# A change to a kernel

A Trainium2 kernel in raw Bass. Each change is traced through the code before it is run; then its result is given, and at the end why.

## The inputs

From the reference program:

~~~python
D_MODEL = 1024
BATCH = 1
SEQ = 512
DEPTH = 1
CHUNK = 64
Q_BLOCK = 128
FOX_HEADS = 8
FOX_HEAD_DIM = 64
FOX_WIDTH = FOX_HEADS * FOX_HEAD_DIM
DIFF_HEADS = 4
DIFF_HEAD_DIM = 64
DIFF_V_DIM = 2 * DIFF_HEAD_DIM
DIFF_WIDTH = DIFF_HEADS * DIFF_V_DIM
N_BRANCH = 2
IN_COLS = 3 * FOX_WIDTH + FOX_HEADS + 3 * DIFF_WIDTH + N_BRANCH * D_MODEL
N_GROUPS = 4
EXPERTS_PER_GROUP = 8
N_EXPERTS = N_GROUPS * EXPERTS_PER_GROUP
TOP_K_EXPERT = 2
D_EXPERT = D_MODEL // 2
MOE_BLOCK = 128
EPS = 1e-6
MIX_WIDTH = D_MODEL
NSA_WIDTH = MIX_WIDTH // 2
NSA_HEAD_DIM = 64
NSA_HEADS = NSA_WIDTH // NSA_HEAD_DIM
NSA_KV_HEADS = 2
NSA_GROUP = NSA_HEADS // NSA_KV_HEADS
NSA_KV_WIDTH = NSA_KV_HEADS * NSA_HEAD_DIM
CMP_STRIDE = 16
CMP_BLOCK = 2 * CMP_STRIDE
CMP_HIDDEN = 4 * NSA_HEAD_DIM
SEL_BLOCK = 64
N_SELECT = 16
WINDOW = 512
FORCED_SCORE = 1.0e4
MLSTM_WIDTH = MIX_WIDTH - NSA_WIDTH
MLSTM_HEADS = 4
MLSTM_V_DIM = MLSTM_WIDTH // MLSTM_HEADS
MLSTM_QK_DIM = MLSTM_V_DIM // 2
def setup_inputs(seed=0):
    out = dict(first_inputs(seed))
    for name, value in second_inputs(seed + 1).items():
        if name != "x":
            out[name + "_2"] = value
    return out
def setup_inputs(seed=0):
    import zlib
    import numpy as np
    out = dict(_drawn_inputs(seed))
    spreads = {}
    factors = {'lam_q1': 8.0,
     'g_subln': 2.99,
     'b_group': 6.534,
     'b_expert': 4.48,
     'g_final': 3.643,
     'cmp_pos_k_2': 64.0,
     'cmp_pos_v_2': 7.589,
     'conv_b_2': 6.98,
     'mlstm_norm_2': 3.799,
     'mix_norm_post_2': 3.595,
     'xattn_norm_pre_2': 4.37,
     'mem_norm_2': 2.757,
     'xattn_norm_post_2': 16.22,
     'ffn_norm_pre_2': 12.398,
     'ffn_norm_post_2': 24.637}
    for name, (base, spread) in spreads.items():
        noise = np.random.default_rng([zlib.crc32(name.encode()), seed]).standard_normal(out[name].shape)
        drawn = base * np.exp(spread * noise) if base else spread * noise
        out[name] = __import__('jax').numpy.asarray(drawn.astype(out[name].dtype))
    for name, factor in factors.items():
        out[name] = (out[name] * factor).astype(out[name].dtype)
    return out
~~~

## The kernel

This version passes the check below. Parts that the changes do not touch are left out, as marked.

~~~python
from contextlib import ExitStack
from itertools import chain
import numpy as np
import concourse.bass as bass
from concourse import mybir
F32 = mybir.dt.float32
FR = mybir.dt.float32r
U32 = mybir.dt.uint32
ALU = mybir.AluOpType
ACT = mybir.ActivationFunctionType
AX = mybir.AxisListType.X
NEG = -1.0e30
# ... lines 13 to 81 left out
def build(nc, io):
    with ExitStack() as ctx:
        S = Signals(nc, ctx)
# ... lines 85 to 196 left out
        after = {n: moe_end + i for i, n in enumerate(("mk0", "nq", "cs", "mk1", "mqk", "ck", "wn", "mv", "cv"))}
# ... lines 198 to 444 left out
        def program(live):
# ... lines 446 to 610 left out
            def go(beats, n):
                for _ in range(n):
                    next(beats, None)
# ... lines 614 to 616 left out
            def share(total, n, s):
                return total * min(s + 1, n) // n - total * min(s, n) // n
# ... lines 619 to 1119 left out
            def diff_beats(s):
                return 3 if s < 2 else 2 if s == 2 else share(24, 15, s - 3)
            def diff_cells(u, m):
                return CELL[(2 * u + m) % 8]
            def pe_diff():
# ... lines 1125 to 1129 left out
                for part, u in steps(16, 2, 3, True):
                    if part == "beat":
                        go(beats, diff_beats(u))
# ... lines 1133 to 1155 left out
            def ve_diff():
# ... lines 1157 to 1159 left out
                for part, u in steps(16, 2, 3, True):
                    if part == "beat":
                        go(beats, diff_beats(u))
# ... lines 1163 to 1190 left out
            def se_diff():
                beats = beside_diff(se_lead, se_keep)
                for part, u in steps(16, 2, 3, True):
                    if part == "beat":
                        go(beats, diff_beats(u))
# ... lines 1196 to 1255 left out
            def fox_beats(s):
                return 2 if s == 0 else share(22, 18, s - 1)
# ... lines 1258 to 1281 left out
            def pe_fox():
# ... lines 1283 to 1287 left out
                for part, u in steps(16, 2, 3, True):
                    if part == "beat":
                        go(beats, fox_beats(u))
# ... lines 1291 to 1319 left out
            def ve_fox():
# ... lines 1321 to 1324 left out
                for part, u in steps(16, 2, 3, True):
                    if part == "beat":
                        tick()
                        go(beats, fox_beats(u))
# ... lines 1329 to 1358 left out
            def se_fox():
# ... lines 1360 to 1363 left out
                for part, u in steps(16, 2, 3, True):
                    if part == "beat":
                        go(beats, fox_beats(u))
# ... lines 1367 to 2118 left out
            def ve_experts():
                places_ = ve_extra_places()
                ve_first_rows(0)
                for b in range(33):
                    if b == 24:
                        go(places_, 1)
# ... lines 2125 to 2139 left out
                    if 4 <= b < 22:
                        go(places_, 2 if b < 6 else 1)
# ... lines 2142 to 2560 left out
                walk_F(ve_lead, "nq", 512, ve_keep("nq", lambda c: nq[:, c, :], scale=0.125))
                def windows(kv):
                    pa0 = PCOL[("pos_k", "pos_v")[kv]][0]
                    pos = par[:, pa0:pa0 + 16].rearrange("p (j o) -> p j o", o=1).broadcast_to([128, 16, 31])
                    for w in ve_at((f"two{kv}", 0), (f"two{kv}", 1)):
                        ve.wait_ge(*w)
                    for g in range(2):
                        src = bass.AP(T2[kv].tensor, T2[kv][:, g, :].offset, [T2[kv].ap[0], [1, 16], [8, 31]])
                        ve.tensor_tensor(XC4[kv][:, :, g, :], src, pos, ALU.add).then_inc(
                            *ve_done("windows", ("xc", kv, g)))
                ve_lead(cs0)
                two_evacs(ve, ve_at, ve_done, 0)
                ve_lead(cs1)
                key_evacs(ve, ve_at, ve_done, 0, 2, kS)
                windows(0)
                key_evacs(ve, ve_at, ve_done, 0, 4, kW)
                windows(1)
                ve_gate_rows()
                vstep(ve.tensor_copy(r_m, r_c), ("m row",))
                vstep(ve.memset(vC4, 0.0))
                value_evacs(ve, ve_at, ve_done, 0)
                ve_lead_to(jobs["mqk"][1])
                for kv in range(2):
                    for w in ve_at(("cmp2", kv)):
                        ve.wait_ge(*w)
                    ps = bank("cmp2", kv)
                    if kv == 0:
                        for g in range(2):
                            for r in range(2):
                                ve.tensor_copy(kCm[64 * r:64 * r + 64, g, 0:31], ps[0:64, 31 * g:31 * g + 31]).then_inc(
                                    *ve_done("vector copies", ("free", "cmp2", 0)))
                        S.close("ve", "nsa in")
                    else:
                        for i in range(4):
                            ve.tensor_copy(vC4[96 - 32 * i:127 - 32 * i, :, i, :], thirds(ps[0:31, 0:128], 2)).then_inc(
                                *ve_done("vector copies", ("compressed values",), ("free", "cmp2", 1)))
                for w in ve_at(("gat",)):
                    ve.wait_ge(*w)
                ve.tensor_copy(gat, thirds(bank("gat")[:, 0:96], 4)).then_inc(
                    *ve_done("vector copies", ("free", "gat")))
                for w in ve_at(("mcol",)):
                    ve.wait_ge(*w)
                ve.tensor_copy(turned_causal, bank("mcol")[:, 128:256]).then_inc(
                    *ve_done("vector copies", ("turned causal",)))
                ve.tensor_copy(mcol[:, 0, :, :], thirds(bank("mcol")[:, 0:16], 4)).then_inc(
                    *ve_done("vector copies", ("mcol0",), ("free", "mcol")))
            def se_project_nsa():
                for w in se_at(*S.ends("combine")):
                    se.wait_ge(*w)
                se_wall()
                walk_F(se_lead, "nq", 512, se_keep("nq", lambda c: nq[:, c, :], scale=0.125))
                se_lead(cs0)
                two_evacs(se, se_at, se_done, 1)
                se_lead(cs1)
                se_gate_rows()
                key_evacs(se, se_at, se_done, 1, 2, kS)
                key_evacs(se, se_at, se_done, 1, 4, kW)
                value_evacs(se, se_at, se_done, 1)
                se_lead_to(jobs["mqk"][0])
                for kv in range(2):
                    if kv:
                        se_lead_to(jobs["mqk"][1])
                    for m in range(2):
                        for w in se_at(("cmp", kv, m)):
                            se.wait_ge(*w)
                        se.activation(hc[kv][:, m, 0:62], bank("cmp", kv, m)[:, 0:62], ACT.Silu).then_inc(
                            *se_done("gates", ("hc", kv, m), ("free", "cmp", kv, m)))
                S.close("se", "nsa in")
                for w in se_at(("mcol",), ("mcol0",)):
                    se.wait_ge(*w)
                se.activation(mcol[:, 1, :, :], thirds(bank("mcol")[:, 16:32], 4), ACT.Exp).then_inc(
                    *se_done("powers", ("mcol1",), ("free", "mcol")))
            def se_conv(c):
                for w in se_at(("prod", "mqk", c), *([("conv", c - 1)] if c else [])):
                    se.wait_ge(*w)
                se.copy(cv[:, 3:515], bank("mqk", c)[:, :]).then_inc(
                    *se_done("scalar copies", ("cv", c), ("free", "mqk", c)))
            def se_conv_gate(c):
                for w in se_at(("conv", c)):
                    se.wait_ge(*w)
# ... lines 2641 to 2649 stand in the diff
                d = qk4[:, c, :]
                for w in ve_at(("cv", c)):
                    ve.wait_ge(*w)
                vstep(ve.tensor_scalar(d, cv[:, 0:512], w0[0], None, ALU.mult))
                def taps(a, b):
                    for k in range(a, b):
                        vstep(ve.scalar_tensor_tensor(d, cv[:, k:k + 512], w0[k], d, ALU.mult, ALU.add),
                              *([("conv", c)] if k == 3 else []))
                taps(1, 2)
                return lambda: taps(2, 4)
            def stack_rows(h):
                mine, other = slice(64 * (h % 2), 64 * (h % 2) + 64), slice(64 - 64 * (h % 2), 128 - 64 * (h % 2))
# ... lines 2662 to 2667 stand in the diff
                mine, other, k, q = stack_rows(h)
                for w in ve_at(("stack high", h), *([("stored", "m row")] if h == 3 else [])):
                    ve.wait_ge(*w)
                ve.tensor_tensor(STACK[h][2][mine, :], q, STACK[h][1][mine, :].bitcast(F32), ALU.subtract).then_inc(
                    *ve_done("stacks low", ("queries low", h)))
                ve.tensor_tensor(STACK[h][0][other, :], k, STACK[h][0][mine, :].bitcast(F32), ALU.subtract).then_inc(
                    *ve_done("stacks low", ("keys low", h)))
            def sp_stack(h):
                mine, other, _, _ = stack_rows(h)
                for w in sp_at(("queries low", h), *([("queries twice", h - 1)] if h else [])):
                    sp.wait_ge(*w)
                for k in (1, 2):
                    sp.dma_start(STACK[h][k][other, :].bitcast(F32), STACK[h][k][mine, :].bitcast(F32)).then_inc(
                        *sp_done("queries twice", ("queries twice", h), by=16))
            def nsa_beats(s):
                return 1 if s < 2 else int(s % 9 in (3, 5, 7, 8))
            def nsa_steps(order):
                n = len(NSA)
                for s in range(n + 3):
                    for part in order:
                        u = s - {"A": 0, "B": 0, "N": 1, "C": 2, "E": 3, "beat": 0}[part]
                        if part == "beat" or 0 <= u < n:
                            yield part, u
            def head_rows(k):
                return slice(64 * k, 64 * k + 64)
            def nsa_scores(u):
                p, i, br = NSA[u]
                buf = NSC[p % 2] if br == 0 else NSR[u % 4]
                return [buf[:, 128 * k:128 * k + 128] for k in range(2)] if br == 0 else \
                    [buf[:, 512 * k:512 * k + 128 * (i + 1)] for k in range(2)]
            def nsa_turns(u):
                p, i, br = NSA[u]
                if br == 0:
                    return [[(k, 0) for k in range(2)]]
                both_ = [[(k, 128 * j) for j in range(i + 1)] for k in range(2)]
                return both_ if i > 1 else [both_[0] + both_[1]]
            def pe_nsa():
                pool[0] = ATTENTION
                beats = chain(beats_F("mqk", H2, 8, banks=BESIDE), beats_C("mv", H2, BESIDE))
                for w in pe_at(*S.ends("nsa in")):
                    te.wait_ge(*w)
                for part, u in nsa_steps(("A", "C", "beat", "E")):
                    if part == "beat":
                        go(beats, nsa_beats(u))
                        continue
                    p, i, br = NSA[u]
                    g = p // 2
                    if part == "A":
                        ps = [take("ns", u, k) for k in range(2)]
                        for m in range(4) if br == 0 else (i,):
                            for k in range(2):
                                r = head_rows(k)
                                q = nq[r, p, 128 * m:128 * m + 128]
                                if br == 0:
                                    it = mm(ps[k][:, 96 - 32 * m:127 - 32 * m], q, kCm[r, g, 0:31], True, True)
                                else:
                                    it = mm(ps[k][:, 0:128 * (i + 1)], q, (kS, kW)[br - 1][r, g, 0:128 * (i + 1)], True,
                                            True)
                        it.then_inc(*pe_done("scores", ("ns", u)))
                    elif part == "C":
                        sc = nsa_scores(u)
                        for n, turns in enumerate(nsa_turns(u)):
                            ps = take("nt", u, n)
                            for w in pe_at(("norm", "nt", u)):
                                te.wait_ge(*w)
                            for m, (k, o) in enumerate(turns):
                                it = te.transpose(ps[:, 128 * m:128 * m + 128], sc[k][:, o:o + 128], ident)
                            it.then_inc(*pe_done("scores turned", ("turned", "nt", u, n)))
                    elif part == "E":
                        ps = take("no", p, hold=True) if br == 0 else bank("no", p)
                        for n in range(len(nsa_turns(u))):
                            for w in pe_at(("pt", "nt", u, n)):
                                te.wait_ge(*w)
                        pt = NPT[u % 2]
                        if br == 0:
                            for w in pe_at(("compressed values",)):
                                te.wait_ge(*w)
                            for m in range(4):
                                for k in range(2):
                                    it = mm(ps[head_rows(k), 128 * m:128 * m + 128], vC4[:, g, m, :],
                                            pt[:, 128 * k:128 * k + 128], m == 0, False)
                        else:
                            for j in range(i + 1):
                                for k in range(2):
                                    o = 128 * ((i + 1) * k + j)
                                    it = mm(ps[head_rows(k), 128 * i:128 * i + 128], (vS, vW)[br - 1][:, j, 64 * g:64 * g + 64],
                                            pt[:, o:o + 128], False, br == 2 and i == j == 3)
                        it.then_inc(*pe_done("values mixed", ("mixed", "nt", u)))
                        if br == 2 and i == 3:
                            give("no", p)
                go_on(beats)
                S.close("pe", "nsa")
            def ve_compressed(u, part):
                p, _, _ = NSA[u]
                heads = nsa_scores(u)
                sc = thirds(NSC[p % 2], 8)[:, :, 0:31]
                def of_groups(a):
                    return a.rearrange("p (k o) -> p k o", o=1).broadcast_to([128, 8, 31])
                if part == "B":
                    for k in range(2):
                        base = U[p % 2][:, k, 31:32]
                        tab = bass.AP(base.tensor, base.offset, [base.ap[0], [128, 4], [16, 31]])
                        step = ve.tensor_tensor(thirds(heads[k], 4)[:, :, 0:31],
                                                thirds(bank("ns", u, k)[:, 0:128], 4)[:, :, 0:31], tab, ALU.add)
                        if k:
                            vstep(step, ("free", "ns", u, 1))
                        else:
                            step.then_inc(*ve_done("scores biased", ("free", "ns", u, 0)))
                    vstep(ve.tensor_reduce(cmax, sc, AX, ALU.max))
                    ve.tensor_scalar(cmask, cmax, -1.0e29, None, ALU.is_ge)
                    ve.tensor_tensor(sc, sc, of_groups(cmax), ALU.subtract).then_inc(
                        *ve_done("maxima", ("max", "ns", u)))
                else:
                    vstep(ve.tensor_reduce(crec, sc, AX, ALU.add))
                    vstep(ve.reciprocal(crec, crec))
                    vstep(ve.tensor_tensor(crec, crec, cmask, ALU.mult))
                    base = gat[:, 0, 6 * p:6 * p + 1]
                    gates = bass.AP(base.tensor, base.offset, [base.ap[0], [3, 2], [24, 4]])
                    vstep(ve.tensor_tensor(thirds(crec, 2), thirds(crec, 2), gates, ALU.mult))
                    ve.tensor_tensor(sc, sc, of_groups(crec), ALU.mult).then_inc(
                        *ve_done("normalized", ("norm", "nt", u)))
            def ve_nsa():
                beats = beside(ve_lead, ("mqk", ve_conv, 4, 2), ("mv", ve_keep("mv", by_columns(mv)), 8, 1), at=2)
                for w in ve_at(*S.ends("nsa in")):
                    ve.wait_ge(*w)
                ve.memset(cv[:, 0:3], 0.0)
                for sc in NSC:
                    ve.memset(thirds(sc, 8)[:, :, 31:32], 0.0)
# ... lines 2796 to 2803 stand in the diff
                    if part == "B":
                        for w in ve_at(("ns", u), *([("U", p)] if br == 0 else []),
                                       *([("turned", "nt", u - 4, len(nsa_turns(u - 4)) - 1)] if u > 3 else [])):
                            ve.wait_ge(*w)
                        if br == 0:
                            ve_compressed(u, part)
                            continue
                        n = 128 * (i + 1)
                        for k in range(2):
                            ve.tensor_tensor_reduce(
                                out=sc[k], in0=bank("ns", u, k)[:, 0:n], in1=U[p % 2][:, k, 512 - n:512], scale=-1.0,
                                scalar=-NEG, op0=ALU.add, op1=ALU.min, accum_out=cell[:, 2 + k:3 + k]).then_inc(
                                *ve_done("maxima", ("free", "ns", u, k), *([("max", "ns", u)] if k else [])))
                    elif part == "N":
                        for w in ve_at(("exp", "ns", u)):
                            ve.wait_ge(*w)
                        if br == 0:
                            ve_compressed(u, part)
                            continue
                        vstep(ve.reciprocal(cell[:, 6:8], cell[:, 4:6]))
                        for k in range(2):
                            o = 3 * (2 * p + k) + br
                            it = ve.tensor_scalar(sc[k], sc[k], cell[:, 6 + k:7 + k], gat[:, 3 - i, o:o + 1], ALU.mult,
                                                  ALU.mult)
                        it.then_inc(*ve_done("normalized", ("norm", "nt", u)))
                    elif part == "E" and i == 3 and p % 2 == 0 and br == 2:
                        for w in ve_at(("mixed", "nt", u)):
                            ve.wait_ge(*w)
                        ve.tensor_copy(nq[:, p, :], bank("no", p)[:, :]).then_inc(
                            *ve_done("vector copies", ("nout", p), ("free", "no", p)))
                go_on(beats)
                S.close("ve", "nsa")
            def se_nsa():
                beats = beside(se_lead, ("mqk", se_conv, 4, 2), ("mv", se_values, 8, 1))
                for w in se_at(*S.ends("nsa in")):
                    se.wait_ge(*w)
# ... lines 2840 to 2847 stand in the diff
                    if part == "B":
                        for w in se_at(("max", "ns", u)):
                            se.wait_ge(*w)
                        if br == 0:
                            rows8 = thirds(NSC[p % 2], 8)[:, :, 0:31]
                            se.activation(rows8, rows8, ACT.Exp).then_inc(*se_done("powers", ("exp", "ns", u)))
                        else:
                            for k in range(2):
                                it = se.activation(sc[k], sc[k], ACT.Exp, bias=cell[:, 2 + k:3 + k], scale=-1.0,
                                                   accum_out=cell[:, 4 + k:5 + k])
                            it.then_inc(*se_done("powers", ("exp", "ns", u)))
                    elif part == "C":
                        at = 0
                        for n, turns in enumerate(nsa_turns(u)):
                            m = 128 * len(turns)
                            for w in se_at(("turned", "nt", u, n), *([("mixed", "nt", u - 2)] if u > 1 else [])):
                                se.wait_ge(*w)
                            se.copy(NPT[u % 2][:, at:at + m], bank("nt", u, n)[:, 0:m]).then_inc(
                                *se_done("turned copies", ("pt", "nt", u, n), ("free", "nt", u, n)))
                            at += m
                    elif part == "E" and i == 3 and p % 2 and br == 2:
                        for w in se_at(("mixed", "nt", u)):
                            se.wait_ge(*w)
                        se.copy(nq[:, p, :], bank("no", p)[:, :]).then_inc(
                            *se_done("scalar copies", ("nout", p), ("free", "no", p)))
                go_on(beats)
                S.close("se", "nsa")
            def sp_nsa():
                sp_used_jobs("mqk")
                for p in (2, 3):
                    for w in sp_at(("max", "ns", 9 * (p - 2) + 8)):
                        sp.wait_ge(*w)
                    sp.dma_start(U[p % 2], Usrc[p]).then_inc(*sp_done(f"position biases {p % 2}", ("U", p), by=16))
                sp_used_jobs("mv")
                for h in range(2):
                    sp_rows("m", (h,), m_kept, NB3[h][0], [("max", "ns", 26)])
                sp_stack(0)
            def sp_ml():
                for w in sp_at(*S.ends("nsa")):
                    sp.wait_ge(*w)
                sp_stack(1)
                for h in (2, 3):
                    sp_rows("m", (h,), m_kept, NB3[h % 2][0], [("mw", 4 * (h - 2) + 3)])
                    sp_stack(h)
                sp_used_jobs("og")
                for w in sp_at(*S.ends("ml")):
                    sp.wait_ge(*w)
                sp_load(lent_back)
            ML_SIDE = {6: [("square", 0)], 7: [("mean", 0)], 8: [("table", 0)], 9: [("spread", 0)],
                       10: [("times", 0), ("square", 1)], 11: [("mean", 1)],
# ... lines 2898 to 2904 stand in the diff
                return nq[:, c, :] if c < 4 else mout[:, c - 4, :], Hh[:, c, :], Hl[:, c, :]
            def pe_ml():
# ... lines 2907 to 2915 stand in the diff
                    h, j = ML[u]
                    o, n = 128 * j, 512 - 128 * j
                    if part == "A":
                        ps = take("ms", u)
                        for w in pe_at(("keys low", h), ("queries twice", h)):
                            te.wait_ge(*w)
                        k, q_hi, q_lo = STACK[h]
                        k = k[:, o:o + 128]
                        mm(ps[:, 0:n], k, q_hi[:, o:512], True, False)
                        mm(ps[:, 0:n], k, q_lo[:, o:512], False, True).then_inc(*pe_done("scores", ("ms", u)))
                    elif part == "E":
                        ps = take("mo", h, hold=True) if j == 0 else bank("mo", h)
                        sums = take("weight sums", h, hold=True) if j == 0 else bank("weight sums", h)
                        for w in pe_at(("weighted", u)):
                            te.wait_ge(*w)
                        sc = SR2[u % 5]
                        for i in range(j, 4):
                            mm(sums[:, i:i + 1], sc[:, 128 * (i - j):128 * (i - j) + 128], ones[:, 0:1],
                               i == j == 0, i == j == 3)
                        mm(ps[:, o:512], mv[:, j, 128 * h:128 * h + 128], sc[:, 0:n], j == 0, j == 3).then_inc(
                            *pe_done("values mixed", ("mixed", "mt", u)))
                        if j == 3:
                            give("mo", h)
                            give("weight sums", h)
                pool[0] = RING
                turn[RING] = 7
            def se_ml_side(what, k):
                if what == "split":
                    for w in se_at(("prod", "og", 3)):
                        se.wait_ge(*w)
                    src, hi, _ = mix_part(k)
                    se_high(src, hi, "mix", k)
                elif what == "mean":
                    for w in se_at(("head variance", k)):
                        se.wait_ge(*w)
                    se.activation(head_rs, head_var, ACT.Sqrt).then_inc(*se_done("roots", ("headroot", "m", k)))
            def se_ogate(c):
                for w in se_at(("prod", "og", c)):
                    se.wait_ge(*w)
                se.copy(ogT[:, c, :], bank("og", c)[:, :]).then_inc(*se_done("scalar copies", ("free", "og", c)))
            def se_ogates():
                for w in se_at(*[("free", "og", c) for c in range(4)]):
                    se.wait_ge(*w)
                se.activation(ogT, ogT, ACT.Sigmoid).then_inc(
                    *se_done("gates", *[("gate m", n) for n in range(4)]))
            def se_ml():
# ... lines 2962 to 2967 stand in the diff
                    tab, sc = NB3[h % 2], SR2[u % 5]
                    for w in se_at(("masked", "m", h), *([("mixed", "mt", u - 5)] if u > 4 else [])):
                        se.wait_ge(*w)
                    if j < 3:
                        se.activation(sc[:, 128:n], tab[0][:, o + 128:512], ACT.Exp, bias=mcol[:, 0, j, h:h + 1])
                    se.activation(sc[:, 0:128], tab[1][:, o:o + 128], ACT.Exp,
                                  bias=mcol[:, 0, j, h:h + 1]).then_inc(*se_done("powers", ("mw", u)))
                for part, u in steps(16, 1, 2):
                    if part == "beat":
                        if u == 13:
                            powers(14)
                            powers(15)
                        go(beats, ml_beats(u) + (u == 13))
                        if u in ML_STACKS:
                            se_stack(ML_STACKS[u])
                        for what, k in ML_SIDE.get(u, []):
                            se_ml_side(what, k)
                        if u == 16:
                            se_ogates()
                        continue
                    h, j = ML[u]
                    if part == "B":
                        if u < 14:
                            powers(u)
                    elif part == "E" and j == 3 and h % 2 == 1:
                        for w in se_at(("mixed", "mt", u)):
                            se.wait_ge(*w)
                        se.copy(mout[:, h, :], bank("mo", h)[:, :]).then_inc(
                            *se_done("scalar copies", ("mout", h), ("free", "mo", h)))
            def ge_ml():
                for h in range(4):
                    if h == 1:
                        for w in ge_at(*S.ends("nsa")):
                            ge.wait_ge(*w)
                    ge_row("m", h, NB3[h % 2], turned_diag, ("turned causal",))
                for c in (1, 3):
                    ge_low(*mix_part(c), "mix", c)
                S.close("ge", "ml")
            def ve_ml_side(what, k):
                if what == "gate":
                    for w in ve_at(("gate m", k)):
                        ve.wait_ge(*w)
                    ve.tensor_tensor(mout[:, k, :], mout[:, k, :], ogT[:, k, :], ALU.mult).then_inc(
                        *ve_done("gated", ("gated m", k)))
                elif what == "split":
                    if k % 2 == 0:
                        ve_low(*mix_part(k), "mix", k)
                elif what == "square":
                    for w in ve_at(("mout", k), ("mixed", "mt", 4 * k + 3)):
                        ve.wait_ge(*w)
                    ve_head(k, "m", what, Pm("mlstm_norm", k))
                    floor, least = head_floor[k], mcol[:, 1, :, k:k + 1].rearrange("p t o -> p (t o)")
                    vstep(ve.tensor_copy(floor, bank("weight sums", k)[:, 0:4]), ("free", "weight sums", k))
                    vstep(ve.scalar_tensor_tensor(floor, floor, -1.0, floor, ALU.mult, ALU.max))
                    vstep(ve.tensor_tensor(floor, floor, least, ALU.max))
                    vstep(ve.scalar_tensor_tensor(floor, floor, EPS, floor, ALU.mult, ALU.mult))
                elif what == "mean":
                    for w in ve_at(("headmean", "m", k)):
                        ve.wait_ge(*w)
                    ve.scalar_tensor_tensor(head_var, bank("head", "m", k)[:, 0:4], 1.0 / 128.0, head_floor[k], ALU.mult,
                                            ALU.add).then_inc(
                        *ve_done("head variances", ("head variance", k), ("free", "head", "m", k)))
                else:
                    ve_head(k, "m", what, Pm("mlstm_norm", k))
            def ve_ml():
# ... lines 3033 to 3038 stand in the diff
                        if u in ML_STACKS:
                            ve_stack(ML_STACKS[u])
                        for what, k in ML_SIDE.get(u, []):
                            ve_ml_side(what, k)
                        continue
                    h, j = ML[u]
                    n, sc = 512 - 128 * j, SR2[u % 5]
                    if part == "B":
                        for w in ve_at(("ms", u), ("mw", u)):
                            ve.wait_ge(*w)
                        ve.scalar_tensor_tensor(sc[:, 0:n], bank("ms", u)[:, 0:n], 0.125, sc[:, 0:n], ALU.mult,
                                                ALU.mult).then_inc(
                            *ve_done("scores weighted", ("weighted", u), ("free", "ms", u)))
                    elif part == "E" and j == 3 and h % 2 == 0:
                        for w in ve_at(("mixed", "mt", u)):
                            ve.wait_ge(*w)
                        ve.tensor_copy(mout[:, h, :], bank("mo", h)[:, :]).then_inc(
                            *ve_done("vector copies", ("mout", h), ("free", "mo", h)))
            def sp_gain(nm, after):
                for w in sp_at(*after):
                    sp.wait_ge(*w)
                sp.dma_start(gpost, io[nm].partition_broadcast(128)).then_inc(
                    *sp_done("row gains", ("gain", nm), by=16))
            def pe_post(job, key, tick):
                early = [split8(key, slice(0, 4)), split8(key, slice(4, 8))]
                for half in range(2):
                    pe_T(f"{job}{half}", H2, tick=tick, early=early if half == 0 else [(), ()])
            def ve_rows_gain(job, nm, half, t):
                c = slice(512 * half, 512 * half + 512)
                for w in ve_at(("psq", nm, 4 * half + t), ("gain", nm)):
                    ve.wait_ge(*w)
                ve.tensor_tensor(ypost[:, t, c], bank(f"{job}{half}", t)[:, :], gpost[:, c], ALU.mult).then_inc(
                    *ve_done("rows times gains", ("y", nm, half, t), ("free", f"{job}{half}", t)))
            def se_rows_square(job, nm, half, t):
                sq, _, _ = post_small[nm]
                m = 4 * half + t
                for w in se_at(("prod", f"{job}{half}", t), *([("psq", nm, m - 2)] if m > 1 else [])):
                    se.wait_ge(*w)
                se.activation(scr[t % 2], bank(f"{job}{half}", t)[:, :], ACT.Square, accum_out=sq[:, m:m + 1]).then_inc(
                    *se_done("squares", ("psq", nm, m), ("free", f"{job}{half}", t)))
            def ve_post(job, nm, tick):
                for half in range(2):
                    def keep(t):
                        ve_rows_gain(job, nm, half, t)
                    walk_T(ve_lead, f"{job}{half}", keep, tick=tick)
            def se_post(job, nm, tick):
                for half in range(2):
                    def square(t):
                        se_rows_square(job, nm, half, t)
                    walk_T(se_lead, f"{job}{half}", square, tick=tick)
            def ve_begin(nm):
                sq, ss, rs = post_small[nm]
                for w in ve_at(("psq", nm, 7)):
                    ve.wait_ge(*w)
                ve.tensor_tensor(ss, sq[:, 0:4], sq[:, 4:8], ALU.add).then_inc(*ve_done("square sums", ("psum", nm)))
                for w in ve_at(("proot", nm)):
                    ve.wait_ge(*w)
                vstep(ve.reciprocal(rs, rs))
            def se_begin(nm):
                _, ss, rs = post_small[nm]
                for w in se_at(("psum", nm)):
                    se.wait_ge(*w)
                se.activation(rs, ss, ACT.Sqrt, bias=eps_t, scale=1.0 / 1024.0).then_inc(
                    *se_done("roots", ("proot", nm)))
            def ve_finish(nm, y, t):
                _, _, rs = post_small[nm]
                ve.scalar_tensor_tensor(X3[:, t, :], y[:, t, :], rs[:, t:t + 1], X3[:, t, :], ALU.mult, ALU.add).then_inc(
                    *ve_done("x added", ("xplus", nm, t)))
            def ve_tile_bias(nm, a, b):
                sq, bias, _ = post_small[nm]
                for w in ve_at(*[("psq", nm, t) for t in range(a, b)]):
                    ve.wait_ge(*w)
                ve.tensor_scalar(bias[:, a:b], sq[:, a:b], 1.0 / 1024.0, EPS, ALU.mult, ALU.add).then_inc(
                    *ve_done("root biases", *[("pbias", nm, t) for t in range(a, b)]))
            def se_post_root(nm, t):
                sq, bias, rs = post_small[nm]
                for w in se_at(("psq", nm, 4 + t), ("pbias", nm, t)):
                    se.wait_ge(*w)
                se.activation(rs[:, t:t + 1], sq[:, 4 + t:5 + t], ACT.Sqrt, bias=bias[:, t:t + 1],
                              scale=1.0 / 1024.0).then_inc(*se_done("roots", ("proot", nm, t)))
# ... lines 3119 to 3274 left out
            def xa_beats(s):
                return share(8, 7, s)
            def beside_xa(lead, keep):
                return beside(lead, ("xq1", keep("xq1", lambda c: xq[:, 4 + c, :], scale=0.0625), 4, 2))
            def pe_xa():
# ... lines 3280 to 3283 left out
                for part, u in steps(16, 3, 4):
                    if part == "beat":
                        go(beats, xa_beats(u))
# ... lines 3287 to 3312 left out
            def ve_xa():
# ... lines 3314 to 3316 left out
                for part, u in steps(16, 3, 4):
                    if part == "beat":
                        go(beats, xa_beats(u) + (u == 7))
# ... lines 3320 to 3345 left out
            def se_xa():
# ... lines 3347 to 3349 left out
                for part, u in steps(16, 3, 4):
                    if part == "beat":
                        go(beats, xa_beats(u) + (u == 7))
# ... lines 3353 to 3696 left out
        S.table, S.live = S.fresh, True
# ... lines 3698 to 3790 left out
~~~

## The check

Each version is built for the chip and then run in the instruction-level simulator with its race detector on. The run must end, and the outputs must be finite and agree with the reference within bounds. A version can fail by a data race, a semaphore race, a deadlock, NaN or inf, wrong values, a read of memory that it has not written, or a refusal by the build. The simulator fills memory that was never written with NaN and refuses most reads of bytes that still belong to an earlier tile.

## Change 1, to the kernel above

~~~diff
--- before.py
+++ after.py
@@ -2641,9 +2641,6 @@
                 se.activation(qk4[:, c, :], qk4[:, c, :], ACT.Silu, bias=Pm("conv_b", c)).then_inc(
                     *se_done("gates", ("qk", c)))
             def se_values(c):
-                if c == 1:
-                    for n in range(4):
-                        se_conv_gate(n)
                 se_keep("mv", by_columns(mv))(c)
             def ve_conv(c):
                 w0 = [par[:, wc + 4 * k + c:wc + 4 * k + c + 1] for k in range(4)]
@@ -2662,6 +2659,8 @@
                 return mine, other, qk4[mine, 2 + h // 2, :], qk4[mine, h // 2, :]
             def se_stack(h):
                 mine, _, k, q = stack_rows(h)
+                for w in se_at(("qk", h // 2), ("qk", 2 + h // 2)):
+                    se.wait_ge(*w)
                 se.copy(STACK[h][0][mine, :], k)
                 se.copy(STACK[h][1][mine, :], q).then_inc(*se_done("stacks high", ("stack high", h)))
             def ve_stack(h):
@@ -2796,8 +2795,6 @@
                 for part, u in nsa_steps(("B", "N", "beat", "E")):
                     if part == "beat":
                         go(beats, nsa_beats(u))
-                        if u == 29:
-                            ve_stack(0)
                         continue
                     p, i, br = NSA[u]
                     cell, sc = NCELL[u % 5], nsa_scores(u)
@@ -2840,8 +2837,6 @@
                 for part, u in nsa_steps(("C", "B", "beat", "E")):
                     if part == "beat":
                         go(beats, nsa_beats(u))
-                        if u == 28:
-                            se_stack(0)
                         continue
                     p, i, br = NSA[u]
                     cell, sc = NCELL[u % 5], nsa_scores(u)
@@ -2898,7 +2893,7 @@
                        12: [("table", 1), ("split", 0)], 13: [("spread", 1), ("split", 1)],
                        14: [("times", 1), ("square", 2), ("split", 2)], 15: [("mean", 2), ("split", 3)],
                        16: [("table", 2)], 17: [("spread", 2)]}
-            ML_STACKS = {0: 1, 3: 2, 7: 3}
+            ML_STACKS = {3: 2, 7: 3}
             def ml_beats(s):
                 return share(8, 13, s)
             def mix_part(c):
@@ -2907,9 +2902,10 @@
                 beats = beats_F("og", H2, 8, banks=BESIDE)
                 for w in pe_at(*kept("mv", 8)):
                     te.wait_ge(*w)
+                go(beats, 4)
                 for part, u in steps(16, 1, 2):
                     if part == "beat":
-                        go(beats, ml_beats(u))
+                        go(beats, share(4, 13, u))
                         for what, k in ML_SIDE.get(u, []):
                             pe_head(k, "m", what)
                         continue
@@ -2962,6 +2958,11 @@
                 beats = beside(se_lead, ("og", se_ogate, 4, 2))
                 for w in se_at(*S.ends("nsa")):
                     se.wait_ge(*w)
+                for h in range(2):
+                    se_conv_gate(h)
+                    se_conv_gate(2 + h)
+                for h in range(2):
+                    se_stack(h)
                 def powers(u):
                     h, j = ML[u]
                     o, n = 128 * j, 512 - 128 * j
@@ -3033,6 +3034,8 @@
                 beats = beside(ve_lead, ("og", lambda c: None, 4, 2))
                 for w in ve_at(*S.ends("nsa"), ("mcol1",)):
                     ve.wait_ge(*w)
+                for h in range(2):
+                    ve_stack(h)
                 for part, u in steps(16, 1, 2):
                     if part == "beat":
                         go(beats, ml_beats(u) + (u == 13))
~~~

### Trace

1. The hunks, in order.
- `se_values`: loses the four `se_conv_gate(n)` calls at `c == 1` (in-place Silu on qk4, signals ("qk", c)).
- `se_stack`: gains waits on ("qk", h // 2) and ("qk", 2 + h // 2).
- `ve_nsa`, `se_nsa`: lose `ve_stack(0)` at beat 29 and `se_stack(0)` at beat 28.
- `ML_STACKS`: loses entry 0: 1.
- `pe_ml`: four "og" beats go before the step loop, then `share(4, 13, u)` instead of `ml_beats(u)`.
- `se_ml`: after the end of "nsa", four gates in order 0, 2, 1, 3, then `se_stack` 0 and 1.
- `ve_ml`: after the end of "nsa" and ("mcol1",), `ve_stack` 0 and 1.

2. Gates. Does each Silu still find its input complete? `se_conv_gate(c)` opens with `for w in se_at(("conv", c))`, and the conv taps that signal it run on VectorE in `ve_nsa`, whose `go_on(beats)` comes before `S.close("ve", "nsa")`. `se_ml` waits on `S.ends("nsa")` first and then on ("conv", c). qk4 therefore holds the convolved value under both waits. No operand of the activation changes, so legality is as before. The gates group is incremented by ScalarE instructions, and in program order the four calls now precede `se_ogates`.

3. Stack reads on ScalarE. `se_stack(0)` copies qk4 tiles 2 and 0, `se_stack(1)` the other halves of the same tiles, `se_stack(2)` and `se_stack(3)` tiles 3 and 1. The gates just in front, on the same engine, write these bytes. The Trainium skill warns that a same-engine read after write needs a semaphore. The new waits name ("qk", 0) and ("qk", 2) for h = 0, 1, and ("qk", 1) and ("qk", 3) for h = 2, 3. Each index matches the tiles read, which closes the hazard.

4. Stack reads on VectorE. `ve_stack(h)` waits ("stack high", h), raised by the second copy. The first copy has no increment of its own, yet VectorE reads `STACK[h][0][mine, :]`. That pair is the same code as before, on a strict FIFO queue according to the Trainium skill. qk4 is read by VectorE only behind stack high, which is behind the qk waits. The subtraction into `STACK[h][0][other, :]` follows on from there.

5. Does the SP queue lock? `sp_nsa` ends with `sp_stack(0)`, which waits ("queries low", 0). That now comes from `ve_ml`, after the "nsa" ends of PE, VE and SE. For a lock, one of those ends must need an SP action behind `sp_stack(0)`. What stands in front is the mqk and mv refills, the U loads and `sp_rows` for heads 0 and 1. Behind it stand `sp_ml`'s waits, `sp_stack` 1, 2 and 3, the rows for heads 2 and 3, the refills of "og" and `sp_load(lent_back)`. None of these feeds an NSA step in the printed lines. SE gates, SE stack 0, VE stack 0, SP copies, PE `A` of u = 0: a straight chain.
For h = 1 SP waits ("queries low", 1) and ("queries twice", 0), both reached. For h = 2 it waits ("mw", 3), which SE raises in `powers(3)`. That needs "masked" for head 0 and no mixed result, since u = 3 is not above 4. `se_stack(2)` at beat 3 needs no PE result. No cycle.

6. Is a STACK buffer overwritten too early? Head 1 was copied at the first ML beat after the "nsa" end and is now copied just in front of the loop, still after that end. Head 0 moves later than before. Heads 2 and 3 keep beats 3 and 7. The allocation of STACK is not printed, but no write moves to before the end of "nsa".

7. PE beat counts. Old cumulative beats are 8(s+1)//13: 0 at s = 0, 1 at s = 1, 2 at s = 3, 3 at s = 4, 4 at s = 6, 5 at s = 8, 8 at s = 12. New ones are 4 + 4(s+1)//13: 4 before the loop, 5 at s = 3, 6 at s = 6, 7 at s = 9, 8 at s = 12. The total is still 8, and PE is never later than before, so ("prod", "og", c) reaches each consumer no later in program order.

8. Can the bank takes block? The "og" job has four columns of two beats. Columns 0 and 1 are produced up front, and the fifth beat, column 2, comes at s = 3. If BESIDE holds two banks, that take waits ("free", "og", 0). `se_ogate(0)` stands at SE's second or third beat, hence at u = 3 or u = 4, since one extra consumer beat at u = 13 suggests a lag of one. SE up to there runs powers for u at most 4, which need no mixed values, and `se_stack(2)`, which needs only qk. SE arrives without PE, so the take is released. Column 3 begins with the seventh beat at s = 9; ("free", "og", 1) comes by SE beat 8, and `powers(8)` needs mixed(3), which PE issues in `E` before s = 9. The up-front banks were last used by "mv", and `kept("mv", 8)` is waited on first.

9. Can the four early beats starve for weights? `beats_F`, `beside` and the leads are left out. If a PE beat needs a piece that `ve_lead` prepares within the same ML beats, VectorE reaches its first such beat at u = 1 only after ("ms", 0), which PE issues after the four. That would be a cycle. Raw loads for the first four were not behind `sp_used_jobs("og")` in the old order either, because SP reaches that only after `sp_stack(3)` at VE beat 7, while PE's fourth beat stood at s = 6. The fifth moved from s = 8 to s = 3. Printed calls show leads running in front of use: `ve_lead_to(jobs["mqk"][1])` and `se_lead_to(jobs["mqk"][1])` complete before NSA's first "mqk" beat. The depth for "og" is in unprinted lines and stays undecided.

10. Values. `ogT` gates are still taken once, at u = 16, after all four ("free", "og", c). `ML_SIDE` calls are unchanged. Every stacked head is produced once: 0 and 1 in front, 2 at beat 3, 3 at beat 7, on both SE and VE. No value changes.

11. Weighing. The riskiest new access is `se_stack`'s read of qk4 directly behind the gates; the added qk waits close it. The chain through `sp_stack(0)` is acyclic. The one open point is a deadlock if the "og" leads do not run far enough in front of PE's four early beats; no printed line establishes it. The forecast is a pass, with deadlock as the main alternative.

Verdict before the run: it passes the check (chance of passing: 62 in 100).

### Result

The version passed the check. It also gave the right result on a Trainium2 chip.

## Why change 1 passed

A near version failed with a data race:

~~~text
RaceCondition: Single-core race (core 0)
READ(otf) without proper synchronization with prior op WRITE(otf) which is Activation instruction #599, but this READ is only synchronized with Activation instructions through #597.
Prior Instruction I-16192 : ACT Activation out=[dt.float32@otf_set+1024:[[4096, 128], [1, 512]]] in=[dt.float32@otf_set+1024:[[4096, 128], [1, 512]], dt.float32@par_set+71:[[124, 128], [1, 1]], 1, 0] func=ActivationFunctionType.Silu  update:S[gates]++1
Current Instruction I-16196 : ACT TensorCopy out=[dt.float32r@junkr_set+1024:[[2048, 64], [1, 512]]] in=[dt.float32@otf_set+1024:[[4096, 64], [1, 512]]] 
~~~

From that version to this one:

~~~diff
--- before.py
+++ after.py
@@ -2660,4 +2660,6 @@
             def se_stack(h):
                 mine, _, k, q = stack_rows(h)
+                for w in se_at(("qk", h // 2), ("qk", 2 + h // 2)):
+                    se.wait_ge(*w)
                 se.copy(STACK[h][0][mine, :], k)
                 se.copy(STACK[h][1][mine, :], q).then_inc(*se_done("stacks high", ("stack high", h)))
~~~

The place most easily broken is the first copy in `se_stack`, which reads tile 2 of `qk4` after the Silu that rewrites it in place on the same engine. The change puts four `se_conv_gate` calls right in front of `se_stack(0)` and `se_stack(1)`. What keeps it right is `for w in se_at(("qk", h // 2), ("qk", 2 + h // 2)):`, tiles 0 and 2 for heads 0 and 1, and 1 and 3 for heads 2 and 3.

The near version differs only by lacking that wait. Its message names the Silu I-16192, writing `otf_set+1024` (2 × 512, tile 2), and the copy I-16196 reading that offset on 64 partitions, synchronized with Activation instructions only through #597 while the write is #599. The copy is likely head 0's, since the message does not name the head.

The deciding rule comes from the message: order on one queue is no synchronization for a read after a write. The Trainium skill's Vector engine page says the same for that engine and gives one ScalarE case.

The kernel before had no such wait. Likely its gates ran well before beat 28, and later exp, `("norm", "nt", u)` and `("turned", "nt", u, n)` waits reached ScalarE again after the Silus.

The trace in hindsight. The forecast was right. Step 3 decided it: it matched each added wait to the tiles that the copies read, and the near version's race is exactly the hazard it named. The beat counts in step 7 recount correctly: old 4 at s = 6, 5 at s = 8; new 5, 6, 7, 8 at s = 3, 6, 9, 12.

Step 8 rested on a guessed lag of the consumers and a supposed bank count, and step 9 on the unprinted depth of the "og" leads. The pass settles that no deadlock follows from the four early beats in the simulator, and the correct chip run agrees. Step 5's acyclic chain through `sp_stack(0)` is likewise borne out.

To carry over. When a change moves an in-place write and its reader close together on one engine, check that for each tile it reads the reader still stands behind a wait that covers the writer, or an explicit drain, because the waits that stood between them may have supplied that order before.
